# A change to a kernel

A Trainium2 kernel in raw Bass. Each change is traced through the code before it is run; then its result is given, and at the end why.

## The inputs

From the reference program:

~~~python
D_MODEL = 1024
BATCH = 1
SEQ = 1024
DEPTH = 1
DEC_BATCH = 1
DEC_SEQ = 64
PAST_LEN = 2048
CHUNK = 64
Q_BLOCK = 128
A_HEADS = 8
NOPE_DIM = 64
ROPE_DIM = 32
V_DIM = 64
Q_LORA = 384
KV_LORA = 256
ROPE_THETA = 10000.0
SM_SCALE = (NOPE_DIM + ROPE_DIM) ** -0.5
R_HEADS = 8
R_HEAD_DIM = 64
R_WIDTH = R_HEADS * R_HEAD_DIM
DECAY_LORA = 64
AAA_LORA = 64
GATE_LORA = 128
RW_COLS = 3 * R_WIDTH + DECAY_LORA + AAA_LORA + GATE_LORA
MLA_COLS = Q_LORA + KV_LORA + ROPE_DIM
IN_COLS = MLA_COLS + RW_COLS
D_MIX = A_HEADS * V_DIM + R_WIDTH
D_FF = -(-8 * D_MODEL // (3 * 256)) * 256
RMS_EPS = 1e-6
LNX_EPS = 64e-5
kernel_name = 'hybrid_mla_rwkv7_stream_step'
~~~

The reference program's inputs, by name, type and shape:

~~~text
x_prompt: float32 [1, 1024, 1024]
x_sample: float32 [1, 64, 1024]
c_prompt: float32 [1, 1024]
c_sample: float32 [1, 1024]
cache_ckv: float32 [1, 1, 2048, 256]
cache_krope: float32 [1, 1, 2048, 32]
state_wkv: float32 [1, 1, 8, 64, 64]
state_shift: float32 [1, 1, 1792]
ada_w: float32 [1, 1024, 6144]
ada_b: float32 [1, 6144]
norm_g: float32 [1, 4, 1024]
w_in: float32 [1, 1024, 2464]
q_norm_g: float32 [1, 384]
kv_norm_g: float32 [1, 256]
w_uq: float32 [1, 384, 768]
w_uk: float32 [1, 256, 8, 64]
w_uv: float32 [1, 256, 8, 64]
rw_mu: float32 [1, 1792]
rw_w0: float32 [1, 512]
rw_w2: float32 [1, 64, 512]
rw_a0: float32 [1, 512]
rw_a2: float32 [1, 64, 512]
rw_g2: float32 [1, 128, 512]
rw_kk: float32 [1, 512]
rw_ka: float32 [1, 512]
rw_rk: float32 [1, 8, 64]
lnx_g: float32 [1, 512]
lnx_b: float32 [1, 512]
w_out: float32 [1, 1024, 1024]
w_gate: float32 [1, 1024, 2816]
w_up: float32 [1, 1024, 2816]
w_down: float32 [1, 2816, 1024]
~~~

## The kernel

This version passes the check below. Parts that the changes do not touch are left out, as marked.

~~~python
from contextlib import ExitStack, contextmanager
import numpy as np
import concourse.bass as bass
from concourse import mybir
F32 = mybir.dt.float32
F32R = mybir.dt.float32r
ALU = mybir.AluOpType
ACT = mybir.ActivationFunctionType
AX_X = mybir.AxisListType.X
P = 128
D = 1024
KD = D // P
TP = 1024
TS = 64
T = TP + TS
PAST = 2048
C = 64
HEADS = 8
PAIRS = HEADS // 2
DH = 64
ROPE = 32
QL, KVL = 384, 256
KQ, KKV = QL // P, KVL // P
RW = 512
KR = RW // P
# ... lines 26 to 29 left out
TM = T + 1
SAMPLE_COL = TP + 1
KEYS = T + PAST
SCALE = (DH + ROPE) ** -0.5
DECAY = float(np.exp(-0.5))
NEG = -1e30
CH = [(0, 364), (364, 364), (728, 360)]
CM = 363
LEVELS = 6
SF = 6
CHUNKS = TP // C
K_IDENT, K_ONES, K_BLOCK, K_GMASK, K_LEVEL, K_EYE2 = 0, 128, 256, 384, 512, 512 + LEVELS * 64
K_EPS = K_EYE2 + 64
K_CS = K_EPS + 4
K_ALL = K_CS + T
V_NORM, V_QG, V_KVG, V_MU, V_W0, V_A0, V_KK, V_KA, V_RK, V_LG, V_LB = 0, 32, 35, 37, 51, 55, 59, 63, 67, 71, 75
V_ADAB, V_C, V_SHIFT = 79, 127, 143
# ... lines 47 to 77 stand in the diff
WB = 6
class Steps:
    def __init__(self, eng, sem):
        self.eng, self.sem, self.base, self.n = eng, sem, 0, 0
    def mark(self, ins):
        ins.then_inc(self.sem, 1)
        self.n += 1
    def wait(self):
        self.eng.wait_ge(self.sem, self.base + self.n)
    def done(self, ins):
        self.mark(ins)
        self.wait()
    @contextmanager
    def loop(self, count, per):
        start = self.base + self.n
        count = count if isinstance(count, range) else range(count)
        with self.eng.Fori(count[0], count[-1] + 1) as i:
            self.base, self.n = (i * per + (start - count[0] * per) if per else start), 0
            yield i
            assert self.n == per, f"the body makes {self.n} steps, not {per}"
        self.base, self.n = start + len(count) * per, 0
def build(nc, d):
    with ExitStack() as ctx:
        def sem(name):
            return ctx.enter_context(nc.semaphore(name))
        def place(start, *tensors):
            out = []
            for name, shape, *dt in tensors:
                out.append(nc.alloc_sbuf_tensor_at(name, shape, dt[0] if dt else F32, offset=start))
                start += -(-int(np.prod(shape[1:])) * 4 // 32) * 32
            return *out, start
        (con, vec, mod, gains, cs_c, omm, oma, sh_out, sm, krope, rstd, WA) = place(
            17 * 1024,
# ... lines 111 to 117 stand in the diff
            WA, ("wraw0", tile), ("wraw1", tile), ("whi0", tile, F32R), ("whi1", tile, F32R), ("wlo0", tile, F32R), ("wlo1", tile, F32R))
        wraw, whi, wlo = [wraw0, wraw1], [whi0, whi1], [wlo0, wlo1]
        hhi, hlo, R2 = place(R1, ("hhi", [P, KD, T], F32R), ("hlo", [P, KD, T], F32R))
        END = nc.sbuf_usable_end
        sq = [P, 4, 364]
        x1, s0, s1, r0, r1, end = place(R2, ("x1", [P, KD, T]), ("sq1_0", sq), ("sq1_1", sq), ("mrow0", [P, P]), ("mrow1", [P, P]))
        sq1, mrow = [s0, s1], [r0, r1]
        assert end <= END
        *slab, end = place(R1, *((f"slab{u}", [P, KD, 512]) for u in range(EARLY)))
        assert end <= R2
        cq, ckv, raw0, raw1, mix, end = place(R2, ("cq", [P, KQ, T]), ("ckv", [P, KKV, T]), ("raw0", [P, TM + 1]), ("raw1", [P, TM + 1]),
# ... lines 129 to 131 left out
        RAW_AT = R2 + (KQ + KKV) * T * 4
        MIX_AT = RAW_AT + 2 * (-(-(TM + 1) * 4 // 32) * 32)
        lw, kk, bb, sqr, rn, w2a2, g2, end = place(R1, ("lw", [P, KR, TM]), ("kk", [P, KR, TM]), ("bb", [P, KR, TM]), ("sqr", [P, TM]),
                                                   ("rn", [P, TM]), ("w2a2", [P, RW]), ("g2", [P, RW]))
        assert end <= R2
        sl0, sl1, end = place(WA, ("sq_lat0", sq), ("sq_lat1", sq))
        sq_lat = [sl0, sl1]
        bn0, bn1, go0, go1, tmp, end = place(WA, ("bn0", [P, TM]), ("bn1", [P, TM]), ("go0", [P, TM]), ("go1", [P, TM]), ("tmp", [P, TM]))
        bonus, gout = [bn0, bn1], [go0, go1]
        assert end <= R1
        cum, pinc0, pneg, bk, ar0, vv, gm0, tt0, xt, bktm0, uv, st0, st1, rhs, end = place(
# ... lines 143 to 148 left out
        assert end <= R1
        gm1, end = place(WA - T * 4, ("gm1", [P, 2, PAIRS, 2 * C]))
        assert end <= WA
        nlev, tt1, end = place(RAW_AT, ("nlev", [P, LEVELS, PAIRS, C]), ("tt1", [P, 2, PAIRS, C]))
        assert end <= MIX_AT
        past, kt0, kt1, qt0, qt1, vt, aw, pinc1, end = place(
            R1, ("past", [P, KKV, PAST]), ("kt0", [P, KEYS]), ("kt1", [P, KEYS]), ("qt0", [P, T]), ("qt1", [P, T]), ("vt", [P, 25, P]), ("aw", [P, 1280]),
# ... lines 156 to 167 stand in the diff
        yt, _ = place(R2, ("yt", [P, KR, T]))
        bon, gat, end = place(MIX_AT, ("bon", [P, KR, T]), ("gat", [P, KR, T]))
        assert end <= OATT_AT
        yn, ysq0, ysq1, LATE_AT = place(R1, ("yn", [P, KR, T]), ("ysq0", [P, T]), ("ysq1", [P, T]))
        ysq = [ysq0, ysq1]
        l0, l1, r0, r1, end = place(LATE_AT, ("late0", [P, KD, 512]), ("late1", [P, KD, 512]), ("mrow2", [P, P]), ("mrow3", [P, P]))
        late, late_row = [l0, l1], [r0, r1]
        assert end <= R2
        m1, x2, s0, s1, end = place(R2, ("m1", [P, KD, T]), ("x2", [P, KD, T]), ("sq2_0", sq), ("sq2_1", sq))
        sq2 = [s0, s1]
        assert end <= END
        acc, ahi, alo, draw, dhi0, dhi1, dlo0, dlo1, sil0, sil1, sil2, end = place(
# ... lines 180 to 184 left out
        x3, _ = place(R1, ("x3", [P, KD, T]))
        s0, s1, end = place(R1 + KD * T * 4, ("sq3_0", sq), ("sq3_1", sq))
        assert end <= R2
        sq3 = [s0, s1]
        ps = ctx.enter_context(nc.psum_tensor("ps", [P, 8, 512], F32))
        ident = con[:, K_IDENT:K_IDENT + P]
# ... lines 191 to 197 left out
        cs = con[:, K_CS:K_CS + T]
# ... lines 199 to 237 left out
        past_in, aw_in = sem("past_in"), sem("aw_in")
        krope_put = sem("krope_put")
        ka_ev, kd_ev, kp_mm = sem("k_even_evicted"), sem("k_odd_evicted"), sem("k_mm")
# ... lines 241 to 246 stand in the diff
        acc_zero = sem("acc_zero")
# ... lines 248 to 264 left out
        def load_weight(eng, m, u, first=False):
# ... lines 266 to 268 left out
        def split_hi(act, m, u, first=False):
# ... lines 270 to 290 left out
        for r, (name, (k, _)) in enumerate(NORMS.items()):
# ... lines 292 to 317 left out
        def norm_root(act, name, c):
# ... lines 319 to 326 left out
            nc.scalar.activation(rstd[:, a:a + n], ps[:, 6 + q % 2, 0:n], ACT.Sqrt, bias=eps_rms, scale=1.0 / width).then_inc(root_ready, 1)
        def norm_recip(dve, name, c):
            a, n = CH[c]
            q = chunk_no[name] + c
# ... lines 331 to 336 stand in the diff
        def slots(emit, numbers, first=0):
            return (unit for x in numbers for unit in emit(first + x, x % 2))
        def slot_units(numbers):
            return sum(SLOT_UNITS if x < SLOTS - 1 else LAST_SLOT_UNITS for x in numbers)
        def over_tiles(ap2, k):
            return ap2.unsqueeze(1).broadcast_to([P, k, ap2.shape[1]])
        def interleave(one, costs, other, steps_other):
            done, work = 0, 0
            for cost in costs:
                next(one)
                work += cost
                while done * sum(costs) < work * steps_other:
                    next(other)
                    done += 1
            assert next(one, None) is None and next(other, None) is None
        FIRST_SLOTS, MID_SLOTS, LAST_SLOTS = range(0, 5), range(1, 5), range(SLOTS - 5, SLOTS)
        block = ctx.enter_context(nc.Block())
        @block.sync
        def _(sp):
            for u in range(2):
                sp.sem_inc(y_sent[u], 16)
            sp.dma_start(con[:, :], d["table"]).then_inc(const_in, 16)
# ... lines 359 to 418 left out
            for e in range(2):
                sp.dma_start(kt[e][64:96, T:KEYS], d["krope_t"]).then_inc(past_in, 16)
            sp.dma_start(state[1][:, :, :].rearrange("p a b -> p (a b)"), d["state0"]).then_inc(state_in, 16)
            def store_y(i, u):
                sp.wait_ge(c_yev, i + 1 + 1)
                sp.dma_start(d["y_chunks"][i, :, :], ybuf[u][:, :, :].rearrange("p a b -> p (a b)")).then_inc(y_sent[u], 16)
            def slot_moves(s, x, hp, aw_at):
                if x == aw_at:
                    sp.wait_ge(vp_mm, 7 * hp + 7)
                    sp.dma_start(aw[:, :], d["att_w"][hp + 1, :, :]).then_inc(aw_in, 16)
# ... lines 429 to 435 left out
            with sp.Fori(1, PAIRS - 1) as hp:
                for x in MID_SLOTS:
                    slot_moves(4 * hp + x, x, hp, 2)
            for x in LAST_SLOTS[:-1]:
                slot_moves(x, x, PAIRS - 1, None)
            sp.wait_ge(c_sev, CHUNKS + 1)
            sp.dma_start(d["wkv"][0, :, :], state[0][:, :, :].rearrange("p a b -> p (a b)")).then_inc(state_out, 16)
# ... lines 443 to 449 stand in the diff
                sp.wait_ge(y_sent[u], 16 * (CHUNKS // 2 + 1 - u) + 16)
# ... lines 451 to 507 left out
        def _(pool):
# ... lines 509 to 523 left out
            def prepare(f, u):
# ... lines 525 to 527 left out
                for e in range(2):
                    r = slice(64 * e, 64 * e + 64)
                    k_half = bk[r, :, C * (1 - e):C * (1 - e) + C]
                    nc.gpsimd.tensor_tensor(k_half, cin[u][r, 4, :, :], pneg[r, :, :], ALU.mult).then_inc(c_k, 1)
            def slot_pool(s, u):
                if not isinstance(s, int) or s <= CHUNKS:
                    pool.wait_ge(c_gm, 2 * s + 2 + 1)
                    pool.wait_ge(c_xmm, LEVELS * s + 1)
                    for l in range(LEVELS):
                        for e in range(2):
                            r = slice(64 * e, 64 * e + 64)
                            lv = con[r, K_LEVEL + C * l:K_LEVEL + C * l + C].unsqueeze(1).broadcast_to([64, PAIRS, C])
                            nc.gpsimd.tensor_tensor(nlev[r, l, :, :], gm[u][r, e, :, 0:C], lv, ALU.mult).then_inc(c_lev, 1)
# ... lines 541 to 550 left out
            with pool.Fori(0, CHUNKS // 2 - 1) as s2:
                for x in (1, 2):
# ... lines 553 to 559 stand in the diff
            pool.wait_ge(lo_ready, 6)
            nc.gpsimd.memset(acc[:, :, :], 0.0).then_inc(acc_zero, 1)
        @block.scalar
        def _(act):
# ... lines 564 to 638 left out
                def place(c):
                    a, n = CH[c]
                    if c < 2:
                        return [(raw[u][:, 1 + a:1 + a + n], 0, n)]
                    return [(raw[u][:, 1 + a:1 + TP], 0, TP - a), (raw[u][:, TM + 1 - TS:TM + 1], TP - a, TS)]
# ... lines 644 to 726 left out
            def slot_scalar(s, u):
# ... lines 728 to 743 left out
                nc.scalar.copy(vz[u][64:128, :, 0:64], v3[64:128, :, 0:64]).then_inc(c_tm, 1)
# ... lines 745 to 763 left out
                for l in range(4, LEVELS):
# ... lines 765 to 819 stand in the diff
                    act.wait_ge(var_mm, j - 1)
# ... lines 821 to 839 left out
            for j in range(KR):
                act.wait_ge(y_norm, j + 1)
                nc.scalar.activation(yt[:, j, :], yt[:, j, :], ACT.Identity, bias=vec[:, V_LB + j:V_LB + j + 1],
# ... lines 843 to 849 stand in the diff
                nc.scalar.copy(dst, src).then_inc(osplit_hi, 1)
# ... lines 851 to 866 left out
            def down_hi(g, u):
                act.wait_ge(d_in, 16 * (2 * g + u + 1))
                act.wait_ge(down_ready, 24 * g + 1)
                nc.scalar.copy(dhi[u][:, :], draw[:, :]).then_inc(d_hi, 1)
# ... lines 871 to 918 left out
        def _(dve):
# ... lines 920 to 944 left out
            def gain(which, at0, plus, last=False):
                g = vec[:, V_NORM + 8 * which:V_NORM + 8 * which + 8].unsqueeze(2).broadcast_to([P, 8, 2])
                ins = nc.vector.scalar_tensor_tensor(out=gains[:, which, :, :], in0=mod[:, at0:at0 + 8, :], scalar=plus, in1=g,
# ... lines 948 to 1064 left out
            def slot_vector(s, u):
# ... lines 1066 to 1095 left out
                for l in range(4, LEVELS):
                    invert_level(s, u, l)
# ... lines 1098 to 1164 stand in the diff
                    dve.wait_ge(mean_mm, 3 * j + c + 1)
                    ins = nc.vector.scalar_tensor_tensor(out=yt[:, j, a:a + n], in0=ps[:, c, 0:n], scalar=-1.0 / DH, in1=yt[:, j, a:a + n],
                                                         op0=ALU.mult, op1=ALU.add)
                    if c < 2:
                        step.mark(ins)
# ... lines 1170 to 1172 left out
            for j in range(KR):
# ... lines 1174 to 1176 left out
                nc.vector.tensor_tensor(yt[:, j, :], yt[:, j, :], yn[:, j, :], ALU.mult).then_inc(y_norm, 1)
            dve.wait_ge(bg_back, 32)
            for j in range(KR):
                dve.wait_ge(y_affine, j + 1)
                step.done(nc.vector.tensor_tensor(yt[:, j, :], yt[:, j, :], bon[:, j, :], ALU.add))
                nc.vector.tensor_tensor(yt[:, j, :], yt[:, j, :], gat[:, j, :], ALU.mult).then_inc(rw_done, 1)
            dve.wait_ge(mod_done, SLABS)
# ... lines 1184 to 1190 stand in the diff
                hi = o_parts(hhi)[i][0].bitcast(F32)
                nc.vector.tensor_tensor(dst, src, hi, ALU.subtract).then_inc(osplit_lo, 1)
# ... lines 1193 to 1196 left out
            def residual(dst, src, which, c, signal):
                parts = [(k, b, w, s) for k in range(KD) for b, w, s in segments(c)]
                for i, (k, b, w, s) in enumerate(parts):
                    ins = nc.vector.scalar_tensor_tensor(out=dst[:, k, b:b + w], in0=src[:, k, b:b + w], scalar=gains[:, which, k, s:s + 1],
# ... lines 1201 to 1290 left out
        def _(pe):
            def before_small():
                pe.sem_inc(waited, 1)
# ... lines 1294 to 1465 left out
                    yield
# ... lines 1467 to 1579 stand in the diff
                    if j:
# ... lines 1581 to 1740 left out
    y, ckv, krope = (got[f"out_{n}"].T for n in ("y", "ckv_out", "krope_out"))
# ... lines 1742 to 1746 left out
~~~

## The check

Each version is built for the chip and then run in the instruction-level simulator with its race detector on. The run must end, and the outputs must be finite and agree with the reference within bounds. A version can fail by a data race, a semaphore race, a deadlock, NaN or inf, wrong values, a read of memory that it has not written, or a refusal by the build. The simulator fills memory that was never written with NaN and refuses most reads of bytes that still belong to an earlier tile.

## Change 1, to the kernel above

~~~diff
--- before.py
+++ after.py
@@ -47,31 +47,61 @@
 V_ALL = 157
 K_CHUNKS = CH + [(T + 512 * j, 512) for j in range(PAST // 512)]
 V_GROUPS = [[0, 1, 2, 3], [4, 5, 6, 7], [8]] + [list(range(9 + 4 * j, 13 + 4 * j)) for j in range(4)]
-PJOBS = 2 * (TP // P)
-JOBS = PJOBS + 2
-QTILES = JOBS // 2
-T_PLAN = [[(a, min(a + 4, jb // 2 + 1)) for a in range(0, jb // 2 + 1, 4)] for jb in range(PJOBS)] + 2 * [[(0, 8), (8, 16), (16, 17)]]
-T_FIRST = [sum(len(x) for x in T_PLAN[:jb]) for jb in range(JOBS + 1)]
-T_GROUPS = T_FIRST[-1]
-def job_units():
-    units = [("scores", 0, 0), ("scores", 1, 0)]
-    for jb in range(JOBS):
-        if jb == PJOBS:
-            units.append(("scores", jb, 0))
-        units += [("turn", jb, g) for g in range(len(T_PLAN[jb]))]
-        if jb + 2 < PJOBS:
-            units.append(("scores", jb + 2, 0))
-        if jb == PJOBS:
-            units.append(("scores", jb + 1, 0))
-        units.append(("values", jb, 0))
-    return units
-JOB_UNITS = job_units()
-def unit_cost(kind, jb, g):
-    tiles = jb // 2 + 1 if jb < PJOBS else 17
-    t0, t1 = T_PLAN[jb][g]
-    return {"scores": P * tiles, "turn": P * (t1 - t0) // 2, "values": P * tiles if jb < PJOBS else TS * tiles}[kind]
-ATT_COSTS = ([KKV * n for _, n in K_CHUNKS] + 2 * [KQ * n for _, n in CH]
-             + [KKV * P * len(t) for t in V_GROUPS] + [unit_cost(*u) for u in JOB_UNITS])
+PROMPT_JOBS = [x for i in range(TP // C // 2) for x in (TP // C - 1 - i, i)]
+SAMPLE_JOB, SAMPLE_PARTS, SAMPLE_AT = TP // C, 4, 6
+SKEYS = TS + PAST
+SPART = SKEYS // SAMPLE_PARTS
+JOB_ORDER = PROMPT_JOBS[:SAMPLE_AT] + [SAMPLE_JOB] + PROMPT_JOBS[SAMPLE_AT:]
+JOBS = len(JOB_ORDER)
+def job_groups(job):
+    n, most = (job // 2 + 1, 4) if job < SAMPLE_JOB else (1 + PAST // P, 3)
+    parts = -(-n // most)
+    return [(n * i // parts, n * (i + 1) // parts) for i in range(parts)]
+TURNS = [(job, t0, t1) for job in JOB_ORDER for t0, t1 in job_groups(job)]
+T_END = {job: i + 1 for i, (job, _, _) in enumerate(TURNS)}
+SCORES = [(job, 0) for job in PROMPT_JOBS[:2]]
+for at, next_job in enumerate(PROMPT_JOBS[2:]):
+    SCORES += [(next_job, 0)] + [(SAMPLE_JOB, at)] * (at < SAMPLE_PARTS)
+S_END = {job: i + 1 for i, (job, _) in enumerate(SCORES)}
+P_END = {job: i + 1 + (SAMPLE_PARTS - 1) * (i >= SAMPLE_AT) for i, job in enumerate(JOB_ORDER)}
+N_SCORES, N_TURNS, N_NORMS, RING = len(SCORES), len(TURNS), P_END[JOB_ORDER[-1]], 3
+assert N_SCORES % 2 == 0 and N_TURNS % RING == 0
+def pair_units(first, last):
+    units = [("keys", l, 0) for l in range(len(K_CHUNKS)) if first]
+    units += [("query", l, 0) for l in range(2 * len(CH))] + [("value", g, 0) for g in range(len(V_GROUPS))]
+    next_keys = [("keys", l, 1) for l in range(len(K_CHUNKS)) if not last]
+    scored, out, before = 0, None, None
+    def scores(count):
+        nonlocal scored
+        new = range(scored, min(scored + count, N_SCORES))
+        scored += len(new)
+        units.extend(("scores", x, 0) for x in new)
+        if not new and next_keys:
+            units.append(next_keys.pop(0))
+        return [("exp", x, 0) for x in new]
+    units += scores(2) + [("norm", JOB_ORDER[0], 0)]
+    for i, job in enumerate(JOB_ORDER):
+        groups = [x for x, turn in enumerate(TURNS) if turn[0] == job]
+        for x in groups:
+            units.append(("turn", x, 0))
+            if out is not None:
+                units.append(("out", out, 0))
+                out = None
+            if x == groups[0]:
+                if i + 1 < JOBS:
+                    units.append(("norm", JOB_ORDER[i + 1], 0))
+                exps = [] if job == SAMPLE_JOB else scores(2 if i < SAMPLE_PARTS else 1)
+            if x == groups[-1]:
+                units += exps
+            if before is not None:
+                units.append(("values", before, 0))
+                if TURNS[before][0] != job:
+                    out = TURNS[before][0]
+            before = x
+    return units + [("out", out, 0), ("values", before, 0), ("out", JOB_ORDER[-1], 0)] + next_keys
+FIRST_UNITS, MID_UNITS, LAST_UNITS = pair_units(True, False), pair_units(False, False), pair_units(False, True)
+def unit_counts(units):
+    return [int(kind not in ("exp", "norm", "out")) for kind, _, _ in units]
 SLOTS = TP // C + 2
 SLOT_UNITS, LAST_SLOT_UNITS = 2 + 1 + 2 * (LEVELS - 1), 4
 EARLY, SLABS = 4, 12
@@ -111,7 +141,7 @@
             ("con", [P, K_ALL]), ("vec", [P, V_ALL]), ("mod", [P, 48, 2]),
             ("gains", [P, 4, 8, 2]),
             ("cs_c", [P, 8, 2]), ("omm", [P, 14]), ("oma", [P, 4]),
-            ("sh_out", [P, 14, 2]), ("sm", [P, 3, 2]),
+            ("sh_out", [P, 14, 2]), ("sm", [P, 32]),
             ("krope", [P, T]), ("rstd", [P, T]))
         tile = [P, KD, P]
         wraw0, wraw1, whi0, whi1, wlo0, wlo1, R1 = place(
@@ -156,12 +186,12 @@
             ("pinc1", [P, PAIRS, C + 1]))
         kt, qt = [kt0, kt1], [qt0, qt1]
         assert end <= R2
-        ci0, ci1, yb0, yb1, vz0, vz1, ar1, bktm1, pr0, pr1, pt0, pt1, rt0, rt1, end = place(
+        ci0, ci1, yb0, yb1, vz0, vz1, ar1, bktm1, pr0, pr1, spr, pt, rt0, rt1, end = place(
             MIX_AT, ("ci0", [P, SF, PAIRS, C]), ("ci1", [P, SF, PAIRS, C]), ("yb0", [P, PAIRS, C]), ("yb1", [P, PAIRS, C]),
             ("vz0", [P, PAIRS, P]), ("vz1", [P, PAIRS, P]), ("ar1", [P, PAIRS, 2 * C]), ("bktm1", [P, PAIRS, P]),
-            ("pr0", [P, TS + PAST]), ("pr1", [P, TS + PAST]), ("pt0", [P, 1088]), ("pt1", [P, 1088]), ("rt0", [P, 364]), ("rt1", [P, 364]))
+            ("pr0", [P, TP]), ("pr1", [P, TP]), ("spr", [P, SKEYS]), ("pt", [P, RING, 4 * P]), ("rt0", [P, 364]), ("rt1", [P, 364]))
         pinc, ar, gm, tt, bktm, vz = [pinc0, pinc1], [ar0, ar1], [gm0, gm1], [tt0, tt1], [bktm0, bktm1], [vz0, vz1]
-        cin, ybuf, probs, pt, rtmp = [ci0, ci1], [yb0, yb1], [pr0, pr1], [pt0, pt1], [rt0, rt1]
+        cin, ybuf, probs, rtmp = [ci0, ci1], [yb0, yb1], [pr0, pr1], [rt0, rt1]
         OATT_AT = (END - PAIRS * T * 4) // 32 * 32
         assert end <= OATT_AT
         oatt, _ = place(OATT_AT, ("oatt", [P, PAIRS, T]))
@@ -241,6 +271,7 @@
         qp_mm, qa_ev, qd_ev = sem("q_mm"), sem("q_nope_evicted"), sem("q_rope_evicted")
         vp_mm, v_ev = sem("v_mm"), sem("v_evicted")
         s_mm, nmax, p_exp, p_norm = sem("scores_ready"), sem("negmax_ready"), sem("exp_ready"), sem("probs_ready")
+        smp_max, smp_scale = sem("sample_negmax_ready"), sem("sample_scale_ready")
         t_mm, t_ev, o_mm, o_ev = sem("probs_t_ready"), sem("probs_t_evicted"), sem("out_heads_ready"), sem("out_evicted")
         osplit_hi, osplit_lo = sem("osplit_hi"), sem("osplit_lo")
         x2_in, x2_done, x2_out = sem("x2_in"), sem("x2_done"), sem("x2_out")
@@ -331,6 +362,21 @@
             dve.wait_ge(root_ready, q + 1)
             nc.vector.reciprocal(rstd[:, a:a + n], rstd[:, a:a + n]).then_inc(rstd_ready, 1)
             dve.wait_ge(rstd_ready, q + 1)
+        def probs_of(job):
+            return spr if job == SAMPLE_JOB else probs[PROMPT_JOBS.index(job) % 2]
+        def tile_rows(job, t):
+            if job == SAMPLE_JOB:
+                return 8 + t, TS + P * (t - 1) if t else 0, P if t else TS
+            return t, P * t, min(P, C * (job + 1) - P * t)
+        def score_pieces(x):
+            job, part = SCORES[x]
+            at, n, step_n = (TP + SPART * part, SPART, SPART // 2) if job == SAMPLE_JOB else (0, C * (job + 1), 512)
+            return [(b, at + s, min(step_n, n - s)) for b, s in enumerate(range(0, n, step_n))]
+        def score_cols(x):
+            job, _ = SCORES[x]
+            banks = ps[:, 2 * (x % 2):2 * (x % 2) + 2, :]
+            return banks[:, :, 0:SPART // 2] if job == SAMPLE_JOB else banks.rearrange("p a b -> p (a b)")[:, 0:C * (job + 1)]
+        NMAX, SUM, RECIP, S_NMAX, S_SUM, S_SCALE, S_ALL, S_TOTAL, S_RECIP = 0, 2, 4, 8, 12, 16, 20, 21, 22
         def at_least(eng, signal, value):
             if not isinstance(value, int) or value > 0:
                 eng.wait_ge(signal, value)
@@ -443,7 +489,7 @@
             store_y(CHUNKS, 0)
             sp.wait_ge(c_sev, CHUNKS + 1 + 1)
             sp.dma_start(d["wkv"][1, :, :], state[1][:, :, :].rearrange("p a b -> p (a b)")).then_inc(state_out, 16)
-            sp.wait_ge(o_ev, QTILES * PAIRS + 1)
+            sp.wait_ge(o_ev, JOBS * PAIRS + 1)
             load_slab = lambda n: sp.dma_start(late[n % 2][:, :, :], ada[:, :, 512 * n:512 * n + 512]).then_inc(late_in[n % 2], 16)
             load_slab(EARLY)
             for u in range(2):
@@ -553,7 +599,7 @@
                     slot_pool(2 * s2 + x, x % 2)
             for x in range(CHUNKS - 1, SLOTS):
                 slot_pool(x, x % 2)
-            pool.wait_ge(o_ev, QTILES * PAIRS + 1)
+            pool.wait_ge(o_ev, JOBS * PAIRS + 1)
             for u in range(2):
                 nc.gpsimd.memset(late_row[u][:, :], 0.0).then_inc(mrow_zero, 1)
             pool.wait_ge(hi_ready, 12)
@@ -765,55 +811,61 @@
                     level_copy(s, l)
                     yield
                     yield
-            def attend_scalar(hp):
-                for l, (dst, n) in enumerate(K_CHUNKS):
-                    act.wait_ge(kp_mm, 7 * hp + l + 1)
-                    nc.scalar.copy(kt[0][0:64, dst:dst + n], ps[0:64, l % 4, 0:n]).then_inc(ka_ev, 1)
-                    yield
-                for e in range(2):
-                    for c, (a, n) in enumerate(CH):
-                        l = 3 * e + c
-                        act.wait_ge(qp_mm, 6 * hp + l + 1)
-                        nc.scalar.mul(qt[e][0:64, a:a + n], ps[0:64, 4 + l % 2, 0:n], SCALE).then_inc(qa_ev, 1)
-                        yield
-                for g, tiles in enumerate(V_GROUPS):
-                    act.wait_ge(vp_mm, 7 * hp + g + 1)
-                    rows = TS if tiles == [8] else P
-                    nc.scalar.copy(vt[0:rows, tiles[0]:tiles[-1] + 1, :],
-                                   ps[0:rows, (7 + g) % 4, 0:P * len(tiles)].rearrange("p (a b) -> p a b", b=P)).then_inc(v_ev, 1)
-                    yield
-                for kind, jb, g in JOB_UNITS:
-                    if kind == "scores":
-                        exponentials(jb, hp)
-                    if kind == "turn":
-                        put_probs(jb, g, hp)
-                    yield
-            def exponentials(jb, hp):
-                u = jb % 2
-                act.wait_ge(nmax, JOBS * hp + jb + 1)
-                act.wait_ge(t_mm, T_GROUPS * hp + (T_FIRST[jb - 1] if jb >= 2 else 0) + 1)
-                if jb < PJOBS:
-                    n = P * (jb // 2 + 1)
-                    dst, src, r = probs[u][:, 0:n], ps[:, 2 * u:2 * u + 2, :].rearrange("p a b -> p (a b)")[:, 0:n], slice(0, P)
+            def attend_scalar(hp, units):
+                for kind, x, ahead in units:
+                    if kind == "keys":
+                        put_keys(x, hp + ahead)
+                    elif kind == "query":
+                        put_query(x, hp)
+                    elif kind == "value":
+                        put_value(x, hp)
+                    elif kind == "exp":
+                        exponentials(x, hp)
+                    elif kind == "turn":
+                        put_probs(x, hp)
+                    yield
+            def put_keys(l, hp):
+                dst, n = K_CHUNKS[l]
+                act.wait_ge(kp_mm, 7 * hp + l + 1)
+                nc.scalar.copy(kt[0][0:64, dst:dst + n], ps[0:64, l % 4, 0:n]).then_inc(ka_ev, 1)
+            def put_query(l, hp):
+                e, (a, n) = l // 3, CH[l % 3]
+                act.wait_ge(qp_mm, 6 * hp + l + 1)
+                nc.scalar.mul(qt[e][0:64, a:a + n], ps[0:64, 4 + l % 2, 0:n], SCALE).then_inc(qa_ev, 1)
+            def put_value(g, hp):
+                tiles = V_GROUPS[g]
+                act.wait_ge(vp_mm, 7 * hp + g + 1)
+                rows = TS if tiles == [8] else P
+                nc.scalar.copy(vt[0:rows, tiles[0]:tiles[-1] + 1, :],
+                               ps[0:rows, (7 + g) % 4, 0:P * len(tiles)].rearrange("p (a b) -> p a b", b=P)).then_inc(v_ev, 1)
+            def exponentials(x, hp):
+                job, part = SCORES[x]
+                act.wait_ge(nmax, N_SCORES * hp + x + 1)
+                if job == SAMPLE_JOB:
+                    act.wait_ge(t_mm, N_TURNS * hp + 1)
+                    dst, at = spr[:, SPART * part:SPART * part + SPART].rearrange("p (a b) -> p a b", a=2), part
+                    stats = (S_NMAX + part, S_SUM + part)
                 else:
-                    dst, src, r = probs[u][0:TS, :].rearrange("p (a b) -> p a b", a=6), ps[0:TS, 0:6, 0:352], slice(0, TS)
-                nc.scalar.activation(dst, src, ACT.Exp, bias=sm[r, 0, u:u + 1], accum_out=sm[r, 1, u:u + 1]).then_inc(p_exp, 1)
-            def put_probs(jb, g, hp):
-                u = jb % 2
-                t0, t1 = T_PLAN[jb][g]
-                act.wait_ge(o_mm, JOBS * hp + max(jb - 1, 0) + 1)
-                act.wait_ge(t_mm, T_GROUPS * hp + T_FIRST[jb] + g + 1 + 1)
-                w = P if jb < PJOBS else TS
-                if jb >= PJOBS and g == 0:
-                    step.mark(nc.scalar.copy(pt[u][0:TS, 0:w], ps[0:TS, 4, 0:w]))
-                    nc.scalar.copy(pt[u][:, w:t1 * w], ps[:, 4, w:t1 * w]).then_inc(t_ev, 1)
-                else:
-                    nc.scalar.copy(pt[u][:, t0 * w:t1 * w], ps[:, 4, 0:(t1 - t0) * w]).then_inc(t_ev, 1)
+                    u = PROMPT_JOBS.index(job) % 2
+                    before = PROMPT_JOBS.index(job) - 2
+                    act.wait_ge(t_mm, N_TURNS * hp + (T_END[PROMPT_JOBS[before]] if before >= 0 else 0) + 1)
+                    dst, stats = probs[u][:, 0:C * (job + 1)], (NMAX + u, SUM + u)
+                nc.scalar.activation(dst, score_cols(x), ACT.Exp, bias=sm[:, stats[0]:stats[0] + 1],
+                                     accum_out=sm[:, stats[1]:stats[1] + 1]).then_inc(p_exp, 1)
+                if job == SAMPLE_JOB and part == SAMPLE_PARTS - 1:
+                    act.wait_ge(smp_max, hp + 1)
+                    nc.scalar.activation(sm[:, S_SCALE:S_SCALE + SAMPLE_PARTS], sm[:, S_NMAX:S_NMAX + SAMPLE_PARTS], ACT.Exp,
+                                         bias=sm[:, S_ALL:S_ALL + 1], scale=-1.0).then_inc(smp_scale, 1)
+            def put_probs(x, hp):
+                _, t0, t1 = TURNS[x]
+                at_least(act, o_mm, N_TURNS * hp + x - RING + 1 + 1)
+                act.wait_ge(t_mm, N_TURNS * hp + x + 1 + 1)
+                nc.scalar.copy(pt[:, x % RING, 0:P * (t1 - t0)], ps[:, 4, 0:P * (t1 - t0)]).then_inc(t_ev, 1)
             prepare_scalar(0, 0)
-            interleave(attend_scalar(0), ATT_COSTS, slots(slot_scalar, FIRST_SLOTS), slot_units(FIRST_SLOTS))
-            with step.loop(range(1, PAIRS - 1), 2 + 4 * 3) as hp:
-                interleave(attend_scalar(hp), ATT_COSTS, slots(slot_scalar, MID_SLOTS, 4 * hp), slot_units(MID_SLOTS))
-            interleave(attend_scalar(PAIRS - 1), ATT_COSTS, slots(slot_scalar, LAST_SLOTS), slot_units(LAST_SLOTS))
+            interleave(attend_scalar(0, FIRST_UNITS), unit_counts(FIRST_UNITS), slots(slot_scalar, FIRST_SLOTS), slot_units(FIRST_SLOTS))
+            with step.loop(range(1, PAIRS - 1), 4 * 3) as hp:
+                interleave(attend_scalar(hp, MID_UNITS), unit_counts(MID_UNITS), slots(slot_scalar, MID_SLOTS, 4 * hp), slot_units(MID_SLOTS))
+            interleave(attend_scalar(PAIRS - 1, LAST_UNITS), unit_counts(LAST_UNITS), slots(slot_scalar, LAST_SLOTS), slot_units(LAST_SLOTS))
             def y_squares(j):
                 act.wait_ge(yc_done, j + 1)
                 if j >= 2:
@@ -843,7 +895,7 @@
                                      scale=vec[:, V_LG + j:V_LG + j + 1]).then_inc(y_affine, 1)
             split_hi(act, OUT_M, 0)
             split_hi(act, OUT_M, 1)
-            act.wait_ge(o_ev, QTILES * PAIRS + 1)
+            act.wait_ge(o_ev, JOBS * PAIRS + 1)
             act.wait_ge(rw_done, KR)
             act.wait_ge(mod_done, SLABS)
             for dst, src in o_parts(hhi):
@@ -1098,67 +1150,74 @@
                     yield
                     if l < LEVELS - 1:
                         yield
-            def job_max(jb, hp):
-                u = jb % 2
-                dve.wait_ge(s_mm, JOBS * hp + jb + 1)
-                if jb < PJOBS:
-                    n = P * (jb // 2 + 1)
-                    scores = ps[:, 2 * u:2 * u + 2, :].rearrange("p a b -> p (a b)")
-                    step.done(nc.vector.memset(scores[0:C, n - C:n], NEG))
-                    nc.vector.tensor_reduce(sm[:, 0, u:u + 1], scores[:, 0:n], AX_X, ALU.max, negate=True).then_inc(nmax, 1)
+            def job_max(x, hp):
+                job, part = SCORES[x]
+                dve.wait_ge(s_mm, N_SCORES * hp + x + 1)
+                if job == SAMPLE_JOB:
+                    nc.vector.tensor_reduce(sm[:, S_NMAX + part:S_NMAX + part + 1], score_cols(x), mybir.AxisListType.XY, ALU.max,
+                                            negate=True).then_inc(nmax, 1)
+                    if part == SAMPLE_PARTS - 1:
+                        dve.wait_ge(nmax, N_SCORES * hp + x + 1)
+                        nc.vector.tensor_reduce(sm[:, S_ALL:S_ALL + 1], sm[:, S_NMAX:S_NMAX + SAMPLE_PARTS], AX_X, ALU.min).then_inc(smp_max, 1)
                 else:
-                    nc.vector.tensor_reduce(sm[0:TS, 0, u:u + 1], ps[0:TS, 0:6, 0:352], mybir.AxisListType.XY, ALU.max, negate=True).then_inc(nmax, 1)
-            def job_norm(jb, hp):
-                u = jb % 2
-                r = slice(0, P if jb < PJOBS else TS)
-                n = P * (jb // 2 + 1) if jb < PJOBS else TS + PAST
-                dve.wait_ge(p_exp, JOBS * hp + jb + 1)
-                step.done(nc.vector.reciprocal(sm[r, 2, u:u + 1], sm[r, 1, u:u + 1]))
-                nc.vector.tensor_scalar(probs[u][r, 0:n], probs[u][r, 0:n], sm[r, 2, u:u + 1], None, ALU.mult).then_inc(p_norm, 1)
-            def put_out(i, hp):
-                a, w = (P * i, P) if i < QTILES - 1 else (TP, TS)
-                dve.wait_ge(o_mm, JOBS * hp + 2 * i + 2 + 1)
-                nc.vector.tensor_copy(oatt[:, bass.ds(hp, 1), a:a + w].rearrange("p a b -> p (a b)"), ps[:, 5, 0:w]).then_inc(o_ev, 1)
-            def attend_vector(hp):
-                for l, (dst, n) in enumerate(K_CHUNKS):
-                    dve.wait_ge(kp_mm, 7 * hp + l + 1)
-                    nc.vector.tensor_copy(kt[1][0:64, dst:dst + n], ps[64:128, l % 4, 0:n]).then_inc(kd_ev, 1)
-                    yield
-                for e in range(2):
-                    for c, (a, n) in enumerate(CH):
-                        l = 3 * e + c
-                        dve.wait_ge(qp_mm, 6 * hp + l + 1)
-                        dve.wait_ge(qd_ev, 6 * hp + l + 1)
-                        step.mark(nc.vector.scalar_tensor_tensor(out=rtmp[0][64:96, 0:n], in0=ps[64:96, 4 + l % 2, 0:n], scalar=SCALE,
-                                                                 in1=cs[64:96, a:a + n], op0=ALU.mult, op1=ALU.mult))
-                        step.done(nc.vector.scalar_tensor_tensor(out=rtmp[1][64:96, 0:n], in0=ps[96:128, 4 + l % 2, 0:n], scalar=SCALE,
-                                                                 in1=cs[96:128, a:a + n], op0=ALU.mult, op1=ALU.mult))
-                        nc.vector.tensor_tensor(qt[e][64:96, a:a + n], rtmp[0][64:96, 0:n], rtmp[1][64:96, 0:n], ALU.add).then_inc(qd_ev, 1)
-                        yield
-                for g in V_GROUPS:
-                    yield
-                pending = []
-                for kind, jb, g in JOB_UNITS:
-                    if kind == "scores":
-                        for x in pending:
-                            job_norm(x, hp)
-                        pending = [jb]
-                        job_max(jb, hp)
-                    else:
-                        for x in pending:
-                            job_norm(x, hp)
-                        pending = []
-                    if kind == "values" and jb % 2:
-                        put_out(jb // 2, hp)
+                    u = PROMPT_JOBS.index(job) % 2
+                    nc.vector.tensor_reduce(sm[:, NMAX + u:NMAX + u + 1], score_cols(x), AX_X, ALU.max, negate=True).then_inc(nmax, 1)
+            def job_norm(job, hp):
+                dve.wait_ge(p_exp, N_SCORES * hp + S_END[job])
+                if job == SAMPLE_JOB:
+                    scale = sm[:, S_SCALE:S_SCALE + SAMPLE_PARTS]
+                    sums = sm[:, S_SUM:S_SUM + SAMPLE_PARTS]
+                    dve.wait_ge(smp_scale, hp + 1)
+                    step.done(nc.vector.tensor_tensor(sums, sums, scale, ALU.mult))
+                    step.done(nc.vector.tensor_reduce(sm[:, S_TOTAL:S_TOTAL + 1], sums, AX_X, ALU.add))
+                    step.done(nc.vector.reciprocal(sm[:, S_RECIP:S_RECIP + 1], sm[:, S_TOTAL:S_TOTAL + 1]))
+                    step.done(nc.vector.tensor_scalar(scale, scale, sm[:, S_RECIP:S_RECIP + 1], None, ALU.mult))
+                    for part in range(SAMPLE_PARTS):
+                        keys = spr[:, SPART * part:SPART * part + SPART]
+                        nc.vector.tensor_scalar(keys, keys, sm[:, S_SCALE + part:S_SCALE + part + 1], None, ALU.mult).then_inc(p_norm, 1)
+                else:
+                    u = PROMPT_JOBS.index(job) % 2
+                    recip, keys = sm[:, RECIP + u:RECIP + u + 1], probs[u][:, 0:C * (job + 1)]
+                    step.done(nc.vector.reciprocal(recip, sm[:, SUM + u:SUM + u + 1]))
+                    nc.vector.tensor_scalar(keys, keys, recip, None, ALU.mult).then_inc(p_norm, 1)
+            def put_out(job, hp):
+                a = C * job
+                dve.wait_ge(o_mm, N_TURNS * hp + T_END[job] + 1)
+                nc.vector.tensor_copy(oatt[:, bass.ds(hp, 1), a:a + C].rearrange("p a b -> p (a b)"), ps[:, 5, 0:C]).then_inc(o_ev, 1)
+            def put_keys(l, hp):
+                dst, n = K_CHUNKS[l]
+                dve.wait_ge(kp_mm, 7 * hp + l + 1)
+                nc.vector.tensor_copy(kt[1][0:64, dst:dst + n], ps[64:128, l % 4, 0:n]).then_inc(kd_ev, 1)
+            def put_query(l, hp):
+                e, (a, n) = l // 3, CH[l % 3]
+                dve.wait_ge(qp_mm, 6 * hp + l + 1)
+                dve.wait_ge(qd_ev, 6 * hp + l + 1)
+                step.mark(nc.vector.scalar_tensor_tensor(out=rtmp[0][64:96, 0:n], in0=ps[64:96, 4 + l % 2, 0:n], scalar=SCALE,
+                                                         in1=cs[64:96, a:a + n], op0=ALU.mult, op1=ALU.mult))
+                step.done(nc.vector.scalar_tensor_tensor(out=rtmp[1][64:96, 0:n], in0=ps[96:128, 4 + l % 2, 0:n], scalar=SCALE,
+                                                         in1=cs[96:128, a:a + n], op0=ALU.mult, op1=ALU.mult))
+                nc.vector.tensor_tensor(qt[e][64:96, a:a + n], rtmp[0][64:96, 0:n], rtmp[1][64:96, 0:n], ALU.add).then_inc(qd_ev, 1)
+            def attend_vector(hp, units):
+                for kind, x, ahead in units:
+                    if kind == "keys":
+                        put_keys(x, hp + ahead)
+                    elif kind == "query":
+                        put_query(x, hp)
+                    elif kind == "scores":
+                        job_max(x, hp)
+                    elif kind == "norm":
+                        job_norm(x, hp)
+                    elif kind == "out":
+                        put_out(x, hp)
                     yield
             dve.wait_ge(state_ready, 4)
             prepare_sums(0, 0)
             prepare_rows(0, 0)
-            interleave(attend_vector(0), ATT_COSTS, slots(slot_vector, FIRST_SLOTS), slot_units(FIRST_SLOTS))
-            with step.loop(range(1, PAIRS - 1), 12 + PJOBS + JOBS + 4 * 8) as hp:
-                interleave(attend_vector(hp), ATT_COSTS, slots(slot_vector, MID_SLOTS, 4 * hp), slot_units(MID_SLOTS))
+            interleave(attend_vector(0, FIRST_UNITS), unit_counts(FIRST_UNITS), slots(slot_vector, FIRST_SLOTS), slot_units(FIRST_SLOTS))
+            with step.loop(range(1, PAIRS - 1), 12 + len(PROMPT_JOBS) + 4 + 4 * 8) as hp:
+                interleave(attend_vector(hp, MID_UNITS), unit_counts(MID_UNITS), slots(slot_vector, MID_SLOTS, 4 * hp), slot_units(MID_SLOTS))
             dve.wait_ge(state_in, 16)
-            interleave(attend_vector(PAIRS - 1), ATT_COSTS, slots(slot_vector, LAST_SLOTS), slot_units(LAST_SLOTS))
+            interleave(attend_vector(PAIRS - 1, LAST_UNITS), unit_counts(LAST_UNITS), slots(slot_vector, LAST_SLOTS), slot_units(LAST_SLOTS))
             dve.wait_ge(y_back, 16 * KR)
             for j in range(KR):
                 for c, (a, n) in enumerate(CH):
@@ -1184,7 +1243,7 @@
             gain(1, 16, 0.0)
             gain(2, 32, 1.0)
             gain(3, 40, 0.0)
-            dve.wait_ge(o_ev, QTILES * PAIRS + 1)
+            dve.wait_ge(o_ev, JOBS * PAIRS + 1)
             dve.wait_ge(rw_done, KR)
             for i, (dst, src) in enumerate(o_parts(hlo)):
                 dve.wait_ge(osplit_hi, i + 1)
@@ -1467,113 +1526,107 @@
             pe.wait_ge(qkv_norm, 6)
             pe.wait_ge(past_in, 48)
             pe.wait_ge(krope_copied, 2)
-            def scores(jb, hp):
-                e, u, i = jb % 2, jb % 2, jb // 2
-                if jb >= PJOBS:
-                    pe.wait_ge(p_exp, JOBS * hp + jb)
-                    pe.wait_ge(t_ev, T_GROUPS * hp + T_FIRST[jb])
-                    pe.wait_ge(o_ev, QTILES * hp + QTILES - 1 + 1)
-                    for b in range(6):
-                        mm = nc.tensor.matmul(ps[0:TS, b, 0:352], qt[e][0:96, TP:T], kt[e][0:96, TP + 352 * b:TP + 352 * b + 352], start=True, stop=True)
+            def scores(x, hp):
+                job, _ = SCORES[x]
+                q0 = TP if job == SAMPLE_JOB else C * job
+                if x >= 2:
+                    pe.wait_ge(p_exp, N_SCORES * hp + x - 1)
                 else:
-                    if jb >= 2:
-                        pe.wait_ge(p_exp, JOBS * hp + jb - 1)
-                    n = P * (i + 1)
-                    for b, n0 in enumerate(range(0, n, 512)):
-                        w = min(512, n - n0)
-                        mm = nc.tensor.matmul(ps[:, 2 * u + b, 0:w], qt[e][0:96, P * i:P * i + P], kt[e][0:96, n0:n0 + w], start=True, stop=True)
+                    pe.wait_ge(v_ev, 7 * hp + 7)
+                    pe.wait_ge(kd_ev, 7 * hp + 7)
+                    pe.wait_ge(qa_ev, 6 * hp + 6)
+                    pe.wait_ge(qd_ev, 6 * hp + 6 + 1)
+                before_small()
+                for b, k0, n in score_pieces(x):
+                    for e in range(2):
+                        mm = nc.tensor.matmul(ps[64 * e:64 * e + 64, 2 * (x % 2) + b, 0:n], qt[e][0:96, q0:q0 + C], kt[e][0:96, k0:k0 + n],
+                                              start=True, stop=True)
                 mm.then_inc(s_mm, 1)
-            def turn(jb, g, hp):
-                u = jb % 2
-                pe.wait_ge(p_norm, JOBS * hp + jb + 1)
-                t0, t1 = T_PLAN[jb][g]
-                tg = T_FIRST[jb] + g
-                if tg >= 1:
-                    pe.wait_ge(t_ev, T_GROUPS * hp + tg)
-                if jb >= PJOBS:
-                    before_small()
+            def turn(x, hp):
+                job, t0, t1 = TURNS[x]
+                pe.wait_ge(p_norm, N_NORMS * hp + P_END[job])
+                at_least(pe, t_ev, N_TURNS * hp + x)
+                before_small()
                 for t in range(t0, t1):
-                    if jb < PJOBS:
-                        mm = nc.tensor.transpose(ps[:, 4, P * (t - t0):P * (t - t0) + P], probs[u][:, P * t:P * t + P], ident)
-                    else:
-                        k0, rows = (0, TS) if t == 0 else (TS + P * (t - 1), P)
-                        mm = nc.tensor.transpose(ps[0:rows, 4, TS * (t - t0):TS * (t - t0) + TS], probs[u][0:TS, k0:k0 + rows], con[0:TS, 0:TS])
+                    _, k0, rows = tile_rows(job, t)
+                    mm = nc.tensor.transpose(ps[0:rows, 4, P * (t - t0):P * (t - t0) + P], probs_of(job)[:, k0:k0 + rows], ident)
                 mm.then_inc(t_mm, 1)
-            def values(jb, hp):
-                e, u, i = jb % 2, jb % 2, jb // 2
-                pe.wait_ge(t_ev, T_GROUPS * hp + T_FIRST[jb + 1])
-                if i >= 1:
-                    pe.wait_ge(o_ev, QTILES * hp + i + 1)
-                r = slice(64 * e, 64 * e + 64)
-                if jb == PJOBS:
-                    pe.wait_ge(p_exp, JOBS * hp + JOBS)
-                if jb >= PJOBS:
-                    before_small()
-                    for t in range(17):
-                        rows = slice(0, TS if t == 0 else P)
-                        mm = nc.tensor.matmul(ps[r, 5, 0:TS], vt[rows, 8 + t, r], pt[u][rows, TS * t:TS * t + TS], start=(t == 0), stop=(t == 16))
+            def values(x, hp):
+                job, t0, t1 = TURNS[x]
+                n = job_groups(job)[-1][1]
+                pe.wait_ge(t_ev, N_TURNS * hp + x + 1)
+                if t0 == 0:
+                    pe.wait_ge(o_ev, JOBS * hp + JOB_ORDER.index(job) + 1)
+                before_small()
+                for t in range(t0, t1):
+                    at, _, rows = tile_rows(job, t)
+                    for e in range(2):
+                        r = slice(64 * e, 64 * e + 64)
+                        mm = nc.tensor.matmul(ps[r, 5, 0:C], vt[0:rows, at, r], pt[0:rows, x % RING, P * (t - t0) + 64 * e:P * (t - t0) + 64 * e + 64],
+                                              start=(t == 0), stop=(t == n - 1))
+                mm.then_inc(o_mm, 1)
+            def keys(l, hp):
+                dst, n = K_CHUNKS[l]
+                if l == 0:
+                    pe.wait_ge(aw_in, 16 * hp + 16)
+                    at_least(pe, p_exp, N_SCORES * hp)
+                if l >= 4:
+                    pe.wait_ge(ka_ev, 7 * hp + l - 3)
+                    pe.wait_ge(kd_ev, 7 * hp + l - 3)
+                for k in range(KKV):
+                    src = ckv[:, k, dst:dst + n] if l < 3 else past[:, k, dst - T:dst - T + n]
+                    mm = nc.tensor.matmul(ps[:, l % 4, 0:n], aw[:, 768 + P * k:768 + P * k + P], src, start=(k == 0), stop=(k == KKV - 1))
+                mm.then_inc(kp_mm, 1)
+            def query(l, hp):
+                e, (a, n) = l // 3, CH[l % 3]
+                if l == 0:
+                    at_least(pe, t_ev, N_TURNS * hp)
+                elif l == 1:
+                    pe.wait_ge(o_ev, JOBS * hp + 1)
                 else:
-                    for t in range(i + 1):
-                        mm = nc.tensor.matmul(ps[r, 5, 0:P], vt[:, t, r], pt[u][:, P * t:P * t + P], start=(t == 0), stop=(t == i))
-                mm.then_inc(o_mm, 1)
-            def attend_tensor(hp):
-                pe.wait_ge(aw_in, 16 * hp + 16)
-                pe.wait_ge(o_ev, QTILES * hp + 1)
-                wq = lambda e, k: aw[:, 384 * e + P * k:384 * e + P * k + P]
-                wk = lambda k: aw[:, 768 + P * k:768 + P * k + P]
-                wv = lambda k: aw[:, 1024 + P * k:1024 + P * k + P]
-                for l, (dst, n) in enumerate(K_CHUNKS):
-                    if l >= 4:
-                        pe.wait_ge(ka_ev, 7 * hp + l - 3)
-                        pe.wait_ge(kd_ev, 7 * hp + l - 3)
+                    pe.wait_ge(qa_ev, 6 * hp + l - 1)
+                    pe.wait_ge(qd_ev, 6 * hp + l - 1 + 1)
+                for k in range(KQ):
+                    mm = nc.tensor.matmul(ps[:, 4 + l % 2, 0:n], aw[:, 384 * e + P * k:384 * e + P * k + P], cq[:, k, a:a + n],
+                                          start=(k == 0), stop=(k == KQ - 1))
+                mm.then_inc(qp_mm, 1)
+            def value(g, hp):
+                tiles = V_GROUPS[g]
+                if g + 3 < 7:
+                    pe.wait_ge(ka_ev, 7 * hp + g + 4)
+                    pe.wait_ge(kd_ev, 7 * hp + g + 4)
+                else:
+                    pe.wait_ge(v_ev, 7 * hp + g - 3)
+                for x, t in enumerate(tiles):
+                    rows = TS if t == 8 else P
                     for k in range(KKV):
-                        src = ckv[:, k, dst:dst + n] if l < 3 else past[:, k, dst - T:dst - T + n]
-                        mm = nc.tensor.matmul(ps[:, l % 4, 0:n], wk(k), src, start=(k == 0), stop=(k == KKV - 1))
-                    mm.then_inc(kp_mm, 1)
-                    yield
-                for e in range(2):
-                    for c, (a, n) in enumerate(CH):
-                        l = 3 * e + c
-                        if l >= 2:
-                            pe.wait_ge(qa_ev, 6 * hp + l - 1)
-                            pe.wait_ge(qd_ev, 6 * hp + l - 1 + 1)
-                        for k in range(KQ):
-                            mm = nc.tensor.matmul(ps[:, 4 + l % 2, 0:n], wq(e, k), cq[:, k, a:a + n], start=(k == 0), stop=(k == KQ - 1))
-                        mm.then_inc(qp_mm, 1)
-                        yield
-                for g, tiles in enumerate(V_GROUPS):
-                    if g + 3 < 7:
-                        pe.wait_ge(ka_ev, 7 * hp + g + 4)
-                        pe.wait_ge(kd_ev, 7 * hp + g + 4)
-                    else:
-                        pe.wait_ge(v_ev, 7 * hp + g - 3)
-                    for x, t in enumerate(tiles):
-                        rows = TS if t == 8 else P
-                        for k in range(KKV):
-                            src = ckv[:, k, P * t:P * t + rows] if t < 9 else past[:, k, P * (t - 9):P * (t - 9) + P]
-                            mm = nc.tensor.matmul(ps[0:rows, (7 + g) % 4, P * x:P * x + P], src, wv(k), start=(k == 0), stop=(k == KKV - 1))
-                    mm.then_inc(vp_mm, 1)
-                    yield
-                pe.wait_ge(v_ev, 7 * hp + 7)
-                pe.wait_ge(kd_ev, 7 * hp + 7)
-                pe.wait_ge(qa_ev, 6 * hp + 6)
-                pe.wait_ge(qd_ev, 6 * hp + 6 + 1)
-                for kind, jb, g in JOB_UNITS:
-                    if kind == "scores":
-                        scores(jb, hp)
+                        src = ckv[:, k, P * t:P * t + rows] if t < 9 else past[:, k, P * (t - 9):P * (t - 9) + P]
+                        mm = nc.tensor.matmul(ps[0:rows, (7 + g) % 4, P * x:P * x + P], src, aw[:, 1024 + P * k:1024 + P * k + P],
+                                              start=(k == 0), stop=(k == KKV - 1))
+                mm.then_inc(vp_mm, 1)
+            def attend_tensor(hp, units):
+                for kind, x, ahead in units:
+                    if kind == "keys":
+                        keys(x, hp + ahead)
+                    elif kind == "query":
+                        query(x, hp)
+                    elif kind == "value":
+                        value(x, hp)
+                    elif kind == "scores":
+                        scores(x, hp)
                     elif kind == "turn":
-                        turn(jb, g, hp)
-                    else:
-                        values(jb, hp)
+                        turn(x, hp)
+                    elif kind == "values":
+                        values(x, hp)
                     yield
             pe.wait_ge(state_ready, 4)
-            interleave(attend_tensor(0), ATT_COSTS, slots(slot_tensor, FIRST_SLOTS), slot_units(FIRST_SLOTS))
+            interleave(attend_tensor(0, FIRST_UNITS), unit_counts(FIRST_UNITS), slots(slot_tensor, FIRST_SLOTS), slot_units(FIRST_SLOTS))
             with pe.Fori(1, PAIRS - 1) as hp:
-                interleave(attend_tensor(hp), ATT_COSTS, slots(slot_tensor, MID_SLOTS, 4 * hp), slot_units(MID_SLOTS))
+                interleave(attend_tensor(hp, MID_UNITS), unit_counts(MID_UNITS), slots(slot_tensor, MID_SLOTS, 4 * hp), slot_units(MID_SLOTS))
             pe.wait_ge(state_in, 16)
-            interleave(attend_tensor(PAIRS - 1), ATT_COSTS, slots(slot_tensor, LAST_SLOTS), slot_units(LAST_SLOTS))
+            interleave(attend_tensor(PAIRS - 1, LAST_UNITS), unit_counts(LAST_UNITS), slots(slot_tensor, LAST_SLOTS), slot_units(LAST_SLOTS))
             pe.wait_ge(y_back, 16 * KR)
-            pe.wait_ge(o_ev, QTILES * PAIRS + 1)
+            pe.wait_ge(o_ev, JOBS * PAIRS + 1)
             pe.wait_ge(c_yev, CHUNKS + 1 + 1)
             for j in range(KR):
                 for c, (a, n) in enumerate(CH):
~~~

### Trace

1. Hunks in order.
 - Constants: `JOB_UNITS`, `T_PLAN` and `ATT_COSTS` give way to per-chunk jobs, `TURNS`, `SCORES`, `pair_units`.
 - `sm` becomes `[P, 32]`. `pr0/pr1` shrink, and `spr` and the ring `pt` are new.
 - New semaphores are `smp_max` and `smp_scale`. New helpers include `probs_of`, `tile_rows`, `score_pieces`, `score_cols`.
 - SP, Pool, ACT, DVE and PE waits on `o_ev` use `JOBS`.
 - The ACT, DVE and PE attention bodies are rewritten over banks 0-5.

2. Tables by hand.
 - `PROMPT_JOBS` = 15,0,14,1,13,2,12,3,11,4,10,5,9,6,8,7. The sample job 16 sits at place 6, so `JOBS` = 17.
 - Jobs 8..15 have two groups each (16), jobs 0..7 one each (8), and the sample has 17 tiles in 6 groups of at most 3. `N_TURNS` = 30, divisible by 3.
 - `SCORES` = 15,0,14,S0,1,S1,13,S2,2,S3,12,... = 20 entries, even. `P_END` is 6 for job 2, 10 for the sample and 20 for the last, matching 16+4 increments of `p_norm`. Both asserts hold.

3. Space.
 - `sm` goes from 32 to 128 bytes, so later bases rise by 96. WA = 17408+18624 = 36032, R1 = 60608, R2 = 130240, MIX_AT = 160768.
 - The new list is 22528+8192+8448+6144+2944 = 48256 bytes, ending at 209024. The old list took 51072 and ended at 211744, so the passing build puts `OATT_AT` at or above that; the new one is 2720 lower.
 - `m1,x2,sq2` ends at 211520, while END must be at least 229152. The `acc` list and the `mix` list have omitted lines, so those totals cannot be formed; growth is 96 bytes.

4. Is the removed `memset(... NEG)` needed? It masked the upper chunk from the lower 64 queries of a 128-row tile. A job now has one chunk of 64 queries and keys `0:C*(job+1)`, with the two heads on partitions 0-63 and 64-127. No hidden key is scored.

5. Score matmuls.
 - Job 15 writes 512+512 columns, job 8 writes 512+64, and a sample part writes 264+264 from key `TP+528*part`, up to 1088+2048 at the end. Each fits its bank.
 - Both heads use `start=True` in one bank. The Trainium skill's PSUM page says the cleared region is the bank times the written quadrants; the heads lie in different quadrants.
 - `values` interleaves two groups in bank 5 in the same manner, so neither clears the other.

6. Bank reuse. `scores(x)` waits `p_exp >= 20hp+x-1`, so exp x-2 has read its banks, and that exp waited for the max. For x = 0,1 it waits all seven `v_ev`, `kd_ev` and the queries. Score 12 needs exp 10, which ACT meets at job 13, earlier in the unit order.

7. Probability buffers. Job 14 reuses `probs[0]` and waits for `t_mm` of job 15 (T_END 2, plus 1). The exp unit comes after that job's last turn in the shared order. Job 7 waits job 6, whose turn is at place 14, and exp 19 is placed right after it. For `spr`, `t_mm >= 30hp+1` covers the previous pair entirely.

8. Ring. `put_probs(x)` waits `o_mm >= 30hp+x-1`. Values x-3 make the count x-2, plus the standing offset 1, which is x-1. The slot `x % 3` is free. For hp=0, x=0 the value -1 is skipped by `at_least`. PE issues values(x-1) after turn(x), needing `t_ev` x and, for a job's first group, `o_ev`.

9. Does a short tile read unwritten memory?
 - Job 0's transpose writes `ps[0:64,4,0:128]`, yet ACT copies all 128 partitions. Bank 4 was fully written on 512 columns by turns 0 and 1, so stale rows are finite.
 - `values` reads only `vt[0:rows]` and `pt[0:rows]`. The same holds for the sample tile 0.

10. Output. Job i's first `values` waits `o_ev >= 17hp+i+1`: i evictions plus the offset. In the unit list "out" of job i-1 comes before that `values`, and its own matmuls earlier still. At the end come out 8, values 29, out 7. `a = 64*16 = 1024` for the sample, in range.

11. Sample softmax.
 - `S_NMAX` holds -m_p, the min gives -M, and ACT computes exp(m_p - M). Sums are scaled, added, inverted, and the scale multiplied, each with `step.done`.
 - Columns 0-5, 8-19, 20, 21 and 22 do not overlap.
 - Could the next pair overwrite `S_NMAX` under the ACT read? DVE has waited `smp_scale >= hp+1` in `job_norm`, which closes it. `S_SUM` and `S_SCALE` are rewritten only after `t_mm`, which followed `p_norm` 10.
 - `NMAX+u` is rewritten after score x, whose PE wait covers exps up to x-2; scores of one parity are at least 2 apart.

12. Step counts. DVE: 12+16+4+32 = 64, as in the loop's `per`. ACT: the attention marks are gone, leaving 12.

13. Keys ahead.
 - The first appears at place 15, after score 19. `keys(0, hp+1)` waits `p_exp >= 20(hp+1)`, and exp 19 is earlier, so no cycle. Banks 0-3 are free.
 - `aw_in` 16(hp+1)+16 comes from SP in the pair's second slot after `vp_mm` 7hp+7, when every reader of `aw` in that pair is done. PE has by then passed about 85 of 100 counted units, so the slots SP needs are issued.
 - ACT and DVE overwrite `kt` only after `kp_mm`. The TensorE page states that matmuls complete in program order, so score reads are over.

14. Removed waits.
 - The old `o_ev >= 17-style hp+1` stood before the keys. Now query 0 (bank 4) waits `t_ev` 30hp, and query 1 (bank 5) waits `o_ev` 17hp+1.
 - At hp=0 the keys lose the wait for `o_ev >= 1`. The increment behind that 1 is left out; `qkv_norm`, `past_in` and `krope_copied` remain. Nothing printed shows a bank reader uncovered.

15. `before_small` is `pe.sem_inc(waited, 1)`. It follows the waits in every new score, turn and value unit. Within a group the size can change from 128 to 64 rows, as for job 14 tile 7, with no call between. Accumulating matmuls start at row 0 in both, and the old sample group mixed 64 and 128 rows too. PE order gives the sum order.

16. Weighing. Counts, offsets, ring and softmax algebra all agree. The riskiest new access is the early key projection into banks 0-3 and `kt`, closed by `at_least(pe, p_exp, N_SCORES * hp)` and `kp_mm`. What remains open is the unseen origin of the offset in `o_ev`. The forecast is that the version passes.

Verdict before the run: it passes the check (chance of passing: 80 in 100).

### Result

The version passed the check. It also gave the right result on a Trainium2 chip.

## Why change 1 passed

A near version deadlocked:

~~~text
DeadlockException: Deadlock detected!
simulate(): machine quiescent with 15 timeline(s) still parked — deadlock:
  Core 0: PE waits for ACT, ACT waits for PE.
  The program has branches, so an instruction said to be still to come may never run.
  Core 0: PE is stuck at I-7613 (Matmult, kernel.py:1577): exp_ready (Sem218) is 12 and must be >= 20. ACT I-1519 (Activation, kernel.py:853) would add 1, but comes 35 instructions after I-1466, where ACT is stuck; 47 more instructions would add to it.
[cut]
~~~

From that version to this one:

~~~diff
--- before.py
+++ after.py
@@ -91,5 +91,5 @@
                 if i + 1 < JOBS:
                     units.append(("norm", JOB_ORDER[i + 1], 0))
-                exps = scores(0 if job == SAMPLE_JOB else 2 if i < SAMPLE_PARTS else 1)
+                exps = [] if job == SAMPLE_JOB else scores(2 if i < SAMPLE_PARTS else 1)
             if x == groups[-1]:
                 units += exps
@@ -99,5 +99,5 @@
                     out = TURNS[before][0]
             before = x
-    return units + [("values", before, 0), ("out", JOB_ORDER[-1], 0)] + next_keys
+    return units + [("out", out, 0), ("values", before, 0), ("out", JOB_ORDER[-1], 0)] + next_keys
 FIRST_UNITS, MID_UNITS, LAST_UNITS = pair_units(True, False), pair_units(False, False), pair_units(False, True)
 def unit_counts(units):
@@ -1547,4 +1547,5 @@
                 pe.wait_ge(p_norm, N_NORMS * hp + P_END[job])
                 at_least(pe, t_ev, N_TURNS * hp + x)
+                before_small()
                 for t in range(t0, t1):
                     _, k0, rows = tile_rows(job, t)
~~~

The schedule could most easily break where `scores()` appends a next-pair key unit when `new` is empty. `keys(0, hp + 1)` waits `at_least(pe, p_exp, N_SCORES * hp)`, which is 20 for pair 1, so all 20 exponentials of pair 0 must come earlier in the unit order.

Calls of `scores` give 2 units, then 2 each at places 0 to 3, then 1 each at places 4 and 5: 12 in all. The near version called `scores(0)` at the sample job, place 6. The range was empty while `next_keys` was not, so a key unit went there. PE waited for 20 with `exp_ready` at 12, exactly as printed. ACT was likely in the same key unit, waiting for `kp_mm`, with its other exponentials behind it.

`exps = [] if job == SAMPLE_JOB else scores(...)` makes no call there. Places 7 to 14 bring the count to 20, and the first empty call is at place 15.

The near version also lacked the final `("out", out, 0)`. At the last job's `values`, `o_ev` would be 1 + 15 = 16 against the required 17. That stall was not run, because the first came earlier. The rule comes from the code, and the message confirms it.

The trace in hindsight. The forecast was right. Step 13 decided it: the first key unit ahead is at place 15, after score 19, and its `p_exp` wait is met by earlier units. Step 10 closed the second risk by listing out 8 before values 29. Step 14 is false in "The old `o_ev >= 17-style hp+1`": the old multiplier was `QTILES`, 18 // 2 = 9, so the wait was 9*hp+1. Step 14 rested on a left-out line, the initial `o_ev` increment. Step 3 left two space totals open; the build settles those. The simulator pass found no fault from the offset or the mixed row sizes in this run.

To carry over. When engine programs are generated from one shared unit list and work of the next iteration is pulled forward, find the exact place where each helper call emits it, zero-count calls included. Count whether its wait is met by units before that place.
